# A change to a kernel

A Trainium2 kernel in raw Bass for eight cores. Each change is traced through the code before it is run; then its result is given, and at the end why.

## The reference

~~~python
import jax, jax.numpy as jnp
from jax import lax
import numpy as np
D_MODEL = 1024
BATCH = 8
SEQ = 8192
DEPTH = 1
DEC_BATCH = 16
DEC_SEQ = 32
PAST_LEN = 2048
CHUNK = 64
SGU_CHUNK = 128
N_SGU_HEADS = 4
SGU_WIDTH = D_MODEL // 2
SGU_HEAD_DIM = SGU_WIDTH // N_SGU_HEADS
N_CONV_GROUPS = 4
CONV_WIDTH = D_MODEL // 2
CONV_K = 3
MIX_WIDTH = SGU_WIDTH + CONV_WIDTH
IN_PROJ = 2 * SGU_WIDTH + 3 * CONV_WIDTH
N_MEM = 256
N_MEM_HEADS = 4
MEM_HEAD_DIM = D_MODEL // N_MEM_HEADS
D_FF = -(-8 * D_MODEL // (3 * 256)) * 256
ALPHA = (2.0 * DEPTH) ** 0.25
BETA = (8.0 * DEPTH) ** -0.25
LN_EPS = 1e-5
kernel_name = 'hybrid_sgu_shortconv_memxattn_step'
def _layernorm(x, g, b):
    xf = x.astype(jnp.float32)
    mu = jnp.mean(xf, axis=-1, keepdims=True)
    xc = xf - mu
    var = jnp.mean(jnp.square(xc), axis=-1, keepdims=True)
    return (xc * lax.rsqrt(var + LN_EPS) * g + b).astype(x.dtype)
def _chunk_mask(n):
    idx = jnp.arange(n) // CHUNK
    return idx[None, :] <= idx[:, None]
def _sgu_prompt(u, v, w_s, b_s):
    bsz, s = v.shape[0], v.shape[1]
    n = s // SGU_CHUNK
    w = jnp.where(_chunk_mask(SGU_CHUNK)[None], w_s, 0.0).astype(v.dtype)
    vc = v.reshape(bsz, n, SGU_CHUNK, N_SGU_HEADS, SGU_HEAD_DIM)
    mixed = jnp.einsum('hij,bnjhc->bnihc', w, vc) + b_s.T[None, None, :, :, None]
    return u * mixed.reshape(u.shape)
def _sgu_sample(u, v, w_s, b_s):
    t = v.shape[1]
    w = jnp.where(_chunk_mask(t)[None], w_s[:, :t, :t], 0.0).astype(v.dtype)
    mixed = jnp.einsum('hij,bjhc->bihc', w, v) + b_s[:, :t].T[None, :, :, None]
    return u * mixed
def _layer(x, conv_prev, mem_k, mem_v, sgu_fn,
           w_in, sgu_ln_g, sgu_ln_b, w_s, b_s, w_conv, w_out, ln_mix_g, ln_mix_b,
           w_q, w_mem_o, ln_mem_g, ln_mem_b,
           w_gate, w_up, w_down, ln_ffn_g, ln_ffn_b):
    bsz, s, _ = x.shape
    z = x @ w_in
    u, v, gb, gc, xin = jnp.split(
        z, np.cumsum([SGU_WIDTH, SGU_WIDTH, CONV_WIDTH, CONV_WIDTH]).tolist(), axis=-1)
    u = u.reshape(bsz, s, N_SGU_HEADS, SGU_HEAD_DIM)
    v = _layernorm(v.reshape(bsz, s, N_SGU_HEADS, SGU_HEAD_DIM), sgu_ln_g, sgu_ln_b)
    a_out = sgu_fn(u, v, w_s, b_s).reshape(bsz, s, SGU_WIDTH)
    cx = gc * xin
    cat = jnp.concatenate([conv_prev, cx], axis=1)
    conv = (cat[:, 0:s] * w_conv[0] + cat[:, 1:s + 1] * w_conv[1]
            + cat[:, 2:s + 2] * w_conv[2])
    conv_state = cat[:, -(CONV_K - 1):]
    b_out = gb * conv
    mix = jnp.concatenate([a_out, b_out], axis=-1) @ w_out
    x = _layernorm(ALPHA * x + mix, ln_mix_g, ln_mix_b)
    q = (x @ w_q).reshape(bsz, s, N_MEM_HEADS, MEM_HEAD_DIM)
    sc = jnp.einsum('bshd,bmhd->bhsm', q, mem_k).astype(jnp.float32) * (MEM_HEAD_DIM ** -0.5)
    p = jax.nn.softmax(sc, axis=-1).astype(x.dtype)
    o = jnp.einsum('bhsm,bmhd->bshd', p, mem_v).reshape(bsz, s, D_MODEL)
    x = _layernorm(ALPHA * x + o @ w_mem_o, ln_mem_g, ln_mem_b)
    f = (jax.nn.silu(x @ w_gate) * (x @ w_up)) @ w_down
    x = _layernorm(ALPHA * x + f, ln_ffn_g, ln_ffn_b)
    return x, conv_state, v
def setup_inputs(seed: int = 0) -> dict:
    key = jax.random.key(seed)
    ks = iter(jax.random.split(key, 40))
    nrm = lambda shape, scale: jax.random.normal(next(ks), shape, jnp.float32) * scale
    gain = lambda shape: 1.0 + nrm(shape, 0.01)
    L = DEPTH
    return {
        'x_prompt': nrm((BATCH, SEQ, D_MODEL), 1.0),
        'x_sample': nrm((DEC_BATCH, DEC_SEQ, D_MODEL), 1.0),
        'cache_mem_k': nrm((L, DEC_BATCH, N_MEM, N_MEM_HEADS, MEM_HEAD_DIM), 1.0),
        'cache_mem_v': nrm((L, DEC_BATCH, N_MEM, N_MEM_HEADS, MEM_HEAD_DIM), BETA),
        'state_conv': nrm((L, DEC_BATCH, CONV_K - 1, CONV_WIDTH), 1.0),
        'mem_prompt': nrm((BATCH, N_MEM, D_MODEL), 1.0),
        'w_in': nrm((L, D_MODEL, IN_PROJ), D_MODEL ** -0.5),
        'sgu_ln_g': gain((L, N_SGU_HEADS, SGU_HEAD_DIM)),
        'sgu_ln_b': nrm((L, N_SGU_HEADS, SGU_HEAD_DIM), 0.01),
        'w_s': nrm((L, N_SGU_HEADS, SGU_CHUNK, SGU_CHUNK), SGU_CHUNK ** -0.5),
        'b_s': gain((L, N_SGU_HEADS, SGU_CHUNK)),
        'w_conv': nrm((L, CONV_K, CONV_WIDTH), CONV_K ** -0.5),
        'w_out': nrm((L, MIX_WIDTH, D_MODEL), BETA * MIX_WIDTH ** -0.5),
        'ln_mix_g': gain((L, D_MODEL)),
        'ln_mix_b': nrm((L, D_MODEL), 0.01),
        'w_q': nrm((L, D_MODEL, D_MODEL), D_MODEL ** -0.5),
        'w_mem_k': nrm((L, D_MODEL, D_MODEL), D_MODEL ** -0.5),
        'w_mem_v': nrm((L, D_MODEL, D_MODEL), BETA * D_MODEL ** -0.5),
        'w_mem_o': nrm((L, D_MODEL, D_MODEL), BETA * D_MODEL ** -0.5),
        'ln_mem_g': gain((L, D_MODEL)),
        'ln_mem_b': nrm((L, D_MODEL), 0.01),
        'w_gate': nrm((L, D_MODEL, D_FF), D_MODEL ** -0.5),
        'w_up': nrm((L, D_MODEL, D_FF), D_MODEL ** -0.5),
        'w_down': nrm((L, D_FF, D_MODEL), BETA * D_FF ** -0.5),
        'ln_ffn_g': gain((L, D_MODEL)),
        'ln_ffn_b': nrm((L, D_MODEL), 0.01),
    }
def reference(x_prompt, x_sample, cache_mem_k, cache_mem_v, state_conv, mem_prompt,
              w_in, sgu_ln_g, sgu_ln_b, w_s, b_s, w_conv, w_out, ln_mix_g, ln_mix_b,
              w_q, w_mem_k, w_mem_v, w_mem_o, ln_mem_g, ln_mem_b,
              w_gate, w_up, w_down, ln_ffn_g, ln_ffn_b):
    hp, hs = x_prompt, x_sample
    bp = x_prompt.shape[0]
    mk_p, mv_p, cv_p, cv_s, sv_s = [], [], [], [], []
    for l in range(DEPTH):
        shared = (w_in[l], sgu_ln_g[l], sgu_ln_b[l], w_s[l], b_s[l], w_conv[l], w_out[l],
                  ln_mix_g[l], ln_mix_b[l], w_q[l], w_mem_o[l], ln_mem_g[l], ln_mem_b[l],
                  w_gate[l], w_up[l], w_down[l], ln_ffn_g[l], ln_ffn_b[l])
        mk = (mem_prompt @ w_mem_k[l]).reshape(bp, N_MEM, N_MEM_HEADS, MEM_HEAD_DIM)
        mv = (mem_prompt @ w_mem_v[l]).reshape(bp, N_MEM, N_MEM_HEADS, MEM_HEAD_DIM)
        pad = jnp.zeros((bp, CONV_K - 1, CONV_WIDTH), hp.dtype)
        hp, cp, _ = _layer(hp, pad, mk, mv, _sgu_prompt, *shared)
        hs, cs, vs = _layer(hs, state_conv[l], cache_mem_k[l], cache_mem_v[l], _sgu_sample, *shared)
        mk_p.append(mk); mv_p.append(mv); cv_p.append(cp); cv_s.append(cs); sv_s.append(vs)
    mem_k_prompt = jnp.stack(mk_p)
    mem_v_prompt = jnp.stack(mv_p)
    conv_prompt = jnp.stack(cv_p)
    conv_sample = jnp.stack(cv_s)
    sgu_v_sample = jnp.stack(sv_s)
    return (hp, hs, mem_k_prompt, mem_v_prompt, conv_prompt, conv_sample, sgu_v_sample)
~~~

## The kernel

This version passes the check below. Parts that the changes do not touch are left out, as marked.

~~~python
import contextlib
import numpy as np
import concourse.bass as bass
import concourse.mybir as mybir
from concourse.bass_utils import run_bass_kernel_spmd
F32 = mybir.dt.float32
BF16 = mybir.dt.bfloat16
AF = mybir.ActivationFunctionType
ALU = mybir.AluOpType
D = 1024
DFF = 2816
ALPHA = 2.0 ** 0.25
EPS = 1e-5
NCORES = 8
# ... lines 15 to 32 left out
        self.dma = dma
        self.stream = stream
        self.cnt = 0
class Sched:
# ... lines 37 to 40 left out
    def op(self, eng, fn, reads=(), writes=(), dma=None, extra_deps=()):
# ... lines 42 to 72 left out
    def emit(self, final_wait_eng="sync"):
# ... lines 74 to 98 left out
        with contextlib.ExitStack() as st:
            sems = {e: st.enter_context(nc.semaphore("s_" + e)) for e in COMPUTE}
            dsems = {s: st.enter_context(nc.semaphore("d_" + s)) for s in self.stream_cnt}
            block = st.enter_context(nc.Block())
            for e in QUEUES:
# ... lines 104 to 106 left out
                def body(eng, ops=ops, e=e):
                    waited = {}
                    dwaited = {}
                    for o in ops:
                        best, dmadeps = o.deps
                        for pe_, d in best.items():
                            if waited.get(pe_, 0) < d.sig:
                                eng.wait_ge(sems[pe_], d.sig)
                                waited[pe_] = d.sig
                        for s, c in dmadeps.items():
                            if dwaited.get(s, 0) < c:
# ... lines 118 to 120 left out
                        if o.dma:
# ... lines 122 to 124 left out
                    if e == final_wait_eng:
                        for s, c in self.stream_cnt.items():
                            if dwaited.get(s, 0) < c:
                                eng.wait_ge(dsems[s], c)
# ... lines 129 to 144 stand in the diff
        tab["gu%d" % j] = 4096
    for h in range(2):
        for p, nk in enumerate((8, 8, 6)):
            tab["d%d%d" % (h, p)] = nk * 512
    return tab
SMP = ("q0", "q1", "sk", "sv", "mo0", "mo1")
def sample_tile(NT):
    return min(6, NT - 2)
# ... lines 153 to 164 stand in the diff
        if t < NT - 1:
            sa += ["in_v"]
        sb += ["gu%d" % j for j in range(11)]
        if t < NT - 1:
            sb += DN
        if t + 1 == ST:
            sb += ["mo0", "mo1"]
    return sa + DN[:4], sb + DN[4:]
def build(NT, debug=False):
    nc = bass.Bass("TRN2", target_bir_lowering=False)
    SEQ = NT * 512
# ... lines 176 to 208 left out
    ST = sample_tile(NT)
    with contextlib.ExitStack() as st:
        def T(name, shape, dt):
            return st.enter_context(nc.sbuf_tensor(name, shape, dt))
        rings = [[T("ringA%d" % i, [128, 4096], BF16) for i in range(NA)], [T("ringB%d" % i, [128, 4096], BF16) for i in range(NB)]]
        xbuf = [T("xbuf%d" % i, [128, 4, D], F32) for i in range(2)]
        F = [T("feat%d" % i, [128, 8, 512], BF16) for i in range(2)]
        F1 = T("F1", [128, 8, 512], BF16)
        hT = T("hT", [128, NKF, 512], BF16)
# ... lines 218 to 220 left out
        lng = [T("lng%d" % i, [128, D], F32) for i in range(3)]
# ... lines 222 to 226 left out
        wT = T("wT", [128, 4, 128], BF16)
# ... lines 228 to 252 left out
        S = Sched(nc)
        op = S.op
        B = {}
        def buf(name, excl=False):
            if name not in B:
                B[name] = Buf(name, excl)
            return B[name]
        b_bank = [buf("bank%d" % i, True) for i in range(8)]
        b_rings = [[buf("ringA%d" % i) for i in range(NA)], [buf("ringB%d" % i) for i in range(NB)]]
        b_hT = [buf("hT%d" % i) for i in range(NKF)]
        b_hTs = [buf("hTs%d" % i) for i in range(NKF)]
        b_F1 = [[buf("F1_%d_%d" % (c, s)) for s in range(4)] for c in range(8)]
        b_F1s = [buf("F1s_%d" % c) for c in range(8)]
        clock = [0]
        zone = [range(8)]
        pairs = [(0, 2, 4, 6)]
# ... lines 269 to 292 left out
            turn["row"] += 1
            return row[i], buf("row%d" % i)
        def mm(out, lhsT, rhs, start, stop, reads, writes):
# ... lines 296 to 301 stand in the diff
            s.x, s.bx = xbuf[t % 2][:, j, :], buf("xb%d_%d" % (t % 2, j))
            cols = slice(j * 128, (j + 1) * 128)
# ... lines 304 to 309 stand in the diff
            s.yst = "yst%d_%d" % (t % 2, j)
            s.sample = False
            return s
        def sample_sub():
            s = Sub()
            s.j, s.SP = 4, 64
            s.x, s.bx = xs_sb[:, :], buf("xs_sb")
# ... lines 317 to 322 stand in the diff
            s.yst = "ysts"
            s.sample = True
            return s
        op("gpsimd", lambda e: e.memset(ident[:], 0.0), writes=[buf("ident")])
        op("gpsimd", lambda e: e.affine_select(out=ident[:], in_=ident[:], compare_op=ALU.not_equal, fill=1.0,
                                                base=0, pattern=[[-1, 128]], channel_multiplier=1),
# ... lines 329 to 336 stand in the diff
        op("scalar", lambda e: e.dma_start(out=wst[:, 0:512], in_=wsT), writes=[b_wst], dma="c_ws")
        op("scalar", lambda e: e.dma_start(out=ws2[32:64, 0:512], in_=wsT[0:32, :]), writes=[b_ws2], dma="c_w2")
        op("scalar", lambda e: e.dma_start(out=cs_sb[:].rearrange("p a b -> p (a b)"), in_=cst), writes=[buf("cs_sb")], dma="c_cs")
        op("scalar", lambda e: e.dma_start(out=bsb[:].rearrange("p a b -> p (a b)"), in_=b_s[0:1, :].to_broadcast([128, 512])),
           writes=[buf("bsb")], dma="c_bs")
        def load_ln(i):
            op("scalar", lambda e: e.dma_start(out=lng[i][:], in_=ln_g[i][0:1, :].to_broadcast([128, D])),
               writes=[buf("lng%d" % i)], dma="c_lg%d" % i)
            op("scalar", lambda e: e.dma_start(out=lnb[i][:], in_=ln_b[i][0:1, :].to_broadcast([128, D])),
               writes=[buf("lnb%d" % i)], dma="c_lb%d" % i)
        def load_sample():
            op("scalar", lambda e: e.dma_start(out=xs_sb[:], in_=xs), writes=[buf("xs_sb")], dma="c_xs")
            op("gpsimd", lambda e: e.dma_start(out=FXs[:].rearrange("p a b -> p (a b)"), in_=xsT), writes=[buf("FXs")], dma="xsT")
        wst3 = wst[:, 0:512].rearrange("p (h i) -> p h i", h=4)
        op("vector", lambda e: e.tensor_copy(out=wT[:], in_=wst3), reads=[b_wst], writes=[buf("wT")])
# ... lines 352 to 358 left out
        def gating_bias():
# ... lines 360 to 363 left out
            for h in range(4):
                op("vector", lambda e, h=h: e.scalar_tensor_tensor(out=bss[:, h, :], in0=bk2[:, h * 32:(h + 1) * 32], scalar=cs_sb[:, h, 8:9],
                                                                   in1=bsb[:, h, 0:32], op0=ALU.mult, op1=ALU.add),
                   reads=[bb2, buf("cs_sb"), buf("bsb")], writes=[buf("bss")])
            for h in range(4):
                op("vector", lambda e, h=h: e.scalar_tensor_tensor(out=bsb[:, h, :], in0=bk[:, h * 128:(h + 1) * 128], scalar=cs_sb[:, h, 8:9],
                                                                   in1=bsb[:, h, :], op0=ALU.mult, op1=ALU.add),
# ... lines 371 to 375 left out
        def cast_ahead(n):
            if n in frow:
                r = frow[n]
                op("gpsimd", lambda e: e.dma_start(out=fsc[r], in_=skd if n == "sk" else svd), writes=[buf("fsc%d" % r)], dma="y_" + n)
            else:
# ... lines 381 to 386 stand in the diff
            while loaded[q] <= min(upto, len(seqs[q]) - 1):
                i = loaded[q]
                loaded[q] += 1
# ... lines 390 to 395 stand in the diff
                       reads=[buf("fsc%d" % r)], writes=[bt], dma="r" + sn)
                    continue
                r, nv = prow[n], tab[n]
                uses = sum(x.count(n) for x in seqs)
                times[n] = times.get(n, 0) + 1
                first = min(TURN.get(n, 1), uses)
                if times[n] <= first and n not in early:
                    op("gpsimd", lambda e, tile=tile, r=r, nv=nv: e.dma_start(out=tile[:, 0:nv], in_=wpk[r, :, 0:nv]),
                       writes=[bt], dma="p" + sn)
                    if times[n] == first and uses > first and n[:2] != "mo":
                        back[q, i] = lambda tile=tile, r=r, nv=nv, bt=bt, sn=sn: op(
                            "sync", lambda e: e.dma_start(out=wsc[r, :, 0:nv], in_=tile[:, 0:nv]),
                            reads=[bt], writes=[buf("wsc%d" % r)], dma="w" + sn)
                    continue
                op("sync", lambda e, tile=tile, r=r, nv=nv: e.dma_start(out=tile[:, 0:nv], in_=wsc[r, :, 0:nv]),
                   reads=[buf("wsc%d" % r)], writes=[bt], dma="r" + sn)
        def use_piece(name, q=0, ahead=None):
            i = used[q]
            assert seqs[q][i] == name, (i, seqs[q][i], name)
            used[q] += 1
            if (q, i) in back:
                back.pop((q, i))()
# ... lines 418 to 427 stand in the diff
               writes=[buf("F%d_%d" % (i, j)) for j in range(4)], dma="xT%d" % i)
        def resid_half(s, bk, bb, half, li):
            sl = slice(half * 512, (half + 1) * 512)
            SP, j = s.SP, s.j
            bS = buf("st2_%d_%d" % (li, j))
            op("vector", lambda e: e.scalar_tensor_tensor(out=s.x[0:SP, sl], in0=s.x[0:SP, sl], scalar=ALPHA, in1=bk[0:SP, :],
                                                          op0=ALU.mult, op1=ALU.add), reads=[bb, s.bx], writes=[s.bx])
            op("vector", lambda e: e.bn_stats(out=st2[0:SP, li, j, half * 6:(half + 1) * 6], in_=s.x[0:SP, sl]),
               reads=[s.bx], writes=[bS])
        def ln_rstd(s, li):
            SP, j = s.SP, s.j
            bS, bM, bV, bR = [buf("%s_%d_%d" % (n, li, j)) for n in ("st2", "mv2", "ve2", "rs2")]
# ... lines 440 to 450 left out
        def ln_shift(s, li):
            SP, j = s.SP, s.j
            bR = buf("rs2_%d_%d" % (li, j))
# ... lines 454 to 472 left out
        def x_to_feat(s):
            to_feat(s.row, s.brow, s.SP, s.F0, [s.bF0])
        def proj_resid(s, pcs, src, b_src, li):
            SP = s.SP
            for half in range(2):
                rg, brg = pcs[half]
                brg = brg if isinstance(brg, list) else [brg]
                bk, bb = take()
                order = (0, 4, 1, 5, 2, 6, 7, 3) if li == 0 else range(8)
                for n, kc in enumerate(order):
                    mm(bk[0:SP, :], src[:, kc, :], rg[:, kc * 512:(kc + 1) * 512], n == 0, n == 7, [b_src[kc]] + brg, [bb])
                resid_half(s, bk, bb, half, li)
                give(bb)
            ln_full(s, li)
        def in_v(s, pc):
            rg, brg = pc
            SP, j = s.SP, s.j
            bk, bb = take()
            for kc in range(8):
                mm(bk[0:SP, :], s.FX[:, kc, :], rg[:, kc * 512:(kc + 1) * 512], kc == 0, kc == 7, [s.bFX, brg], [bb])
            s.vbank = bk, bb
        def v_stats(s):
            SP, j = s.SP, s.j
            bk, bb = s.vbank
            bS, bM, bV, bR, bN = [buf("%s_%d" % (n, j)) for n in ("st6", "mv4", "ve4", "rs4", "nm4")]
            for h in range(4):
                op("vector", lambda e, h=h: e.bn_stats(out=st6[0:SP, j, h, :], in_=bk[0:SP, h * 128:(h + 1) * 128]), reads=[bb], writes=[bS])
            for h in range(4):
                op("vector", lambda e, h=h: e.bn_aggr(out=mv4[0:SP, j, h, :], in_=st6[0:SP, j, h, :]), reads=[bS], writes=[bM])
            op("vector", lambda e: e.tensor_scalar(out=ve4[0:SP, j, :], in0=mv4[0:SP, j, :, 1], scalar1=EPS, scalar2=None, op0=ALU.add),
               reads=[bM], writes=[bV])
            op("gpsimd", lambda e: e.tensor_tensor(out=rs4[0:SP, j, :], in0=ve4[0:SP, j, :], in1=mhalf[0:SP, :], op=ALU.pow),
               reads=[bV, buf("mhalf")], writes=[bR])
        def v_norm(s):
            SP, j = s.SP, s.j
            bk, bb = s.vbank
            bM, bR, bN = [buf("%s_%d" % (n, j)) for n in ("mv4", "rs4", "nm4")]
            if not s.sample:
# ... lines 511 to 519 stand in the diff
            op("sync", lambda e: e.dma_start(out=g_[0:64, 0:512], in_=sgu_g[0:1, :].to_broadcast([64, 512])), writes=[bg], dma="c_g")
            op("sync", lambda e: e.dma_start(out=b_[0:64, 0:512], in_=sgu_b[0:1, :].to_broadcast([64, 512])), writes=[bb_], dma="c_b")
            for h in range(4):
                hs = slice(h * 128, (h + 1) * 128)
                op("vector", lambda e, h=h, hs=hs: e.tensor_scalar(out=n_[0:64, hs], in0=bk[0:64, hs], scalar1=mv4[0:64, j, h, 0:1],
                                                                   scalar2=rs4[0:64, j, h:h + 1], op0=ALU.subtract, op1=ALU.mult),
                   reads=[bb, bM, bR], writes=[bn])
            give(bb)
            op("scalar", lambda e: e.activation(out=v_ln_s[:], in_=n_[0:64, 0:512], func=AF.Copy), reads=[bn], writes=[buf("v_lns")])
            op("vector", lambda e: e.tensor_tensor(out=g_[0:64, 0:512], in0=n_[0:64, 0:512], in1=g_[0:64, 0:512], op=ALU.mult),
               reads=[bn, bg], writes=[bg])
            op("vector", lambda e: e.tensor_tensor(out=b_[0:64, 0:512], in0=g_[0:64, 0:512], in1=b_[0:64, 0:512], op=ALU.add),
               reads=[bg, bb_], writes=[bb_])
            op("sync", lambda e: e.dma_start(out=sv_o, in_=b_[0:64, 0:512]), reads=[bb_], dma="o_sv")
# ... lines 534 to 543 stand in the diff
            sg, bsg = take_scr()
            cx, bcx = take_scr()
            acc, bac = take_scr()
            us, bus = take_scr()
            op("vector", lambda e: e.scalar_tensor_tensor(out=sg[:, 0:512].rearrange("p (s i) -> p s i", s=4), in0=b0.rearrange("p (s i) -> p s i", s=4),
                                                          scalar=cs_sb[:, m, 7:8], in1=bsb[:, m:m + 1, :].to_broadcast([128, 4, 128]),
                                                          op0=ALU.mult, op1=ALU.add),
               reads=[bb0, buf("bsb"), buf("cs_sb")], writes=[bsg])
            for g in range(4):
                bk, bb = take()
                bks.append((bk, bb))
                for kc in range(8):
                    w = rg[:, kc * 512 + g * 128:kc * 512 + (g + 1) * 128]
                    mm(bk[:, :], w, FX[:, kc, :], kc == 0, kc == 7, bFX + [brg], [bb])
                    if smp:
                        mm(bs_[:, g * 64:(g + 1) * 64], w, FXs[:, kc, :], kc == 0, kc == 7, [buf("FXs"), brg], [bbs])
                if g == 0:
                    op("scalar", lambda e, bk=bk: e.activation(out=cx[:, 2:514], in_=bk, func=AF.Copy), reads=[bb], writes=[bcx])
            (bgc, bbgc), (bgb, bbgb), (bu, bbu) = bks[1:]
            op("scalar", lambda e: e.activation(out=us[:, 0:512], in_=bu, func=AF.Copy), reads=[bbu], writes=[bus])
            op("vector", lambda e: e.tensor_copy(out=cx[:, 0:2], in_=halo_p[:, m, :]), reads=[buf("halo_p")], writes=[bcx])
            op("vector", lambda e: e.tensor_tensor(out=cx[:, 2:514], in0=bgc, in1=cx[:, 2:514], op=ALU.mult),
               reads=[bbgc, bcx], writes=[bcx])
            op("vector", lambda e: e.tensor_scalar(out=acc[:, 0:512], in0=cx[:, 0:512], scalar1=cs_sb[:, m, 4:5], scalar2=None, op0=ALU.mult),
               reads=[bcx, buf("cs_sb")], writes=[bac])
            for q in (1, 2):
                op("vector", lambda e, q=q: e.scalar_tensor_tensor(out=acc[:, 0:512], in0=cx[:, q:q + 512], scalar=cs_sb[:, m, 4 + q:5 + q],
# ... lines 571 to 580 stand in the diff
            (s1, b1), (s2, b2), (s3, b3), (s4, b4) = [take_scr() for q in range(4)]
            xi_, us_, ac_, sg_ = s2[:, 0:64], s4[:, 0:64], s3[:, 0:64], s1[:, 0:64]
            op("scalar", lambda e: e.activation(out=xi_, in_=bs_[:, 0:64], func=AF.Copy), reads=[bbs], writes=[b2])
            op("scalar", lambda e: e.activation(out=us_, in_=bs_[:, 192:256], func=AF.Copy), reads=[bbs], writes=[b4])
# ... lines 585 to 588 left out
            op("vector", lambda e: e.tensor_tensor(out=cxs[:, :, 2:34], in0=v3(bs_[:, 64:128]), in1=v3(xi_), op=ALU.mult),
               reads=[bbs, b2], writes=[bcs])
            op("vector", lambda e: e.tensor_scalar(out=v3(ac_), in0=cxs[:, :, 0:32], scalar1=cs_sb[:, m, 4:5], scalar2=None, op0=ALU.mult),
# ... lines 592 to 608 left out
        def softmax_rows(s, pair, bb2, r0, r1):
            j = s.j
            bN, bD, bR = buf("nmx%d" % j), buf("den%d" % j), buf("rdn%d" % j)
# ... lines 612 to 623 left out
        def scores(s, pcs):
            pair, got = take(True)
            for (bk, bbk), (rg, brg) in zip(got, pcs):
                brg = brg if isinstance(brg, list) else [brg]
                for kc in range(8):
                    mm(bk[:, :], s.F0[:, kc, :], rg[:, kc * 512:(kc + 1) * 512], kc == 0, kc == 7, [s.bF0] + brg, [bbk])
            s.row, s.brow = take_row()
            bb2 = [b for a, b in got]
            softmax_rows(s, pair, bb2, 0, 128)
            give(*bb2)
        def p_to_feat(s):
            to_feat(s.row, s.brow, s.SP, s.F1, s.bF1)
        def sample_q(s):
            for n in range(2):
                rg, brg = use_piece("q%d" % n)
# ... lines 639 to 646 left out
        def sample_softmax(s):
            rg, brg = use_piece("sk", 0, 1)
# ... lines 649 to 660 left out
        def sample_o(s):
            rg, brg = use_piece("sv")
# ... lines 663 to 676 left out
        def gate_up(t, f, pc, smp):
            rg, brg = pc
# ... lines 679 to 693 left out
            sg, bsg = take_scr()
# ... lines 695 to 697 left out
            if smp:
                s1, b1 = take_scr()
# ... lines 700 to 721 left out
        def down_half(subs, half):
            was, zone[0] = zone[0], range(4)
            bks = [take() for s in subs[:4]]
            zone[0] = (7,)
            bks += [take() for s in subs[4:]]
            zone[0] = was
            def lazy():
                for p in range(3):
                    yield use_piece("d%d%d" % (half, p), 1)
            gen = down_mms(subs, bks, lazy())
            def d(n):
                for _ in range(n):
                    if next(gen) == NKF:
                        for s, (bk, bb) in zip(subs, bks):
                            down_resid(s, bk, bb, half)
                        if half == 0:
                            for s in subs:
                                down_stats(s, 0)
            return d
        def ln3_steps(s):
# ... lines 742 to 745 left out
            def c():
                ln_shift(s, 2)
                op("sync", lambda e: e.dma_start(out=s.y, in_=s.x[0:SP]), reads=[s.bx], dma=s.yst)
            return [a, lambda: ln_scale(s, 2), c]
        def skew(lists):
            out = []
            n = max([len(x) + i for i, x in enumerate(lists)] or [0])
            for k in range(n):
                for i, x in enumerate(lists):
                    if 0 <= k - i < len(x):
                        out.append(x[k - i])
            return out
        KT = hT[:, 0:4, :].rearrange("p a b -> p (a b)").rearrange("p (c m) -> p c m", c=8)
# ... lines 759 to 767 stand in the diff
                    m = q * 2 + i
                    for kc in range(8):
                        mm(bk[:, i * 256:(i + 1) * 256], rg[:, kc * 512 + m * 128:kc * 512 + (m + 1) * 128], memb[:, kc, :],
                           kc == 0, kc == 7, b_mem + [brg], [bb])
                c = n * 4 + q * 2
                sg, bsg = take_scr()
                op("scalar", lambda e, bk=bk, sg=sg: e.activation(out=sg[:, 0:512], in_=bk, func=AF.Copy), reads=[bb], writes=[bsg])
                op("vector", lambda e, bk=bk, c=c: e.tensor_copy(out=KT[:, c:c + 2, :], in_=bk.rearrange("p (c m) -> p c m", c=2)),
                   reads=[bb], writes=bKT)
                give(bb)
                op("sync", lambda e, sg=sg, c=c: e.dma_start(
# ... lines 779 to 785 stand in the diff
                for hh in range(2):
                    for dc in range(2):
                        o = (hh * 2 + dc) * 1024 + dm * 128
                        mm(bk[:, hh * 256:(hh + 1) * 256], rg[:, o:o + 128], KT[:, n * 4 + hh * 2 + dc, :], dc == 0, dc == 1,
                           bKT + [brg], [bb])
                op("scalar", lambda e, bk=bk, dm=dm: e.activation(out=dst[:, dm * 512:(dm + 1) * 512], in_=bk, func=AF.Copy, scale=1.0 / 16.0),
# ... lines 792 to 799 stand in the diff
                bk, bb = take()
                for dc in range(2):
                    kc = h * 2 + dc
                    mm(bk[:, :], KT[:, kc, mc * 128:(mc + 1) * 128], rg[:, kc * 512:(kc + 1) * 512], dc == 0, dc == 1,
                       bKT + [brg], [bb])
                op("scalar" if i % 2 else "vector",
                   (lambda e, bk=bk, i=i: e.activation(out=dst[:, i * 512:(i + 1) * 512], in_=bk, func=AF.Copy)) if i % 2 else
                   (lambda e, bk=bk, i=i: e.tensor_copy(out=dst[:, i * 512:(i + 1) * 512], in_=bk)),
# ... lines 808 to 869 stand in the diff
            if 1 < t < NT:
                steps += [lambda j=j: load_x(t, j) for j in range(4)]
            nf = [0]
# ... lines 873 to 876 left out
            def f(n=1, quiet=False):
                for _ in range(n):
                    if nf[0] == NKF:
                        return
                    if nf[0] % 2 == 0:
                        pcf[0] = use_piece("gu%d" % (nf[0] // 2), 1)
                    gate_up(t - 1, nf[0], pcf[0], smp_f)
                    nf[0] += 1
                    if not quiet:
                        step()
            if t == NT:
                x_to_feat(prev[2])
                x_to_feat(prev[3])
                f(NKF)
                while steps:
                    step()
                pcs = [use_piece(n, 0, 3) for n in DN[:4]] + [use_piece(n, 1) for n in DN[4:]]
                for s in prev:
                    for half in range(2):
                        bk, bb = take()
                        for k in down_mms([s], [(bk, bb)], pcs[half * 3:half * 3 + 3]):
                            pass
                        down_resid(s, bk, bb, half)
                        if half == 0:
                            down_stats(s, 0)
# ... lines 902 to 907 stand in the diff
            x_to_feat(prev[2])
            in_v(subs[0], pc)
            x_to_feat(prev[3])
            in_v(subs[1], pc)
            if smp_f:
                x_to_feat(prev[4])
            v_stats(subs[0])
            v_stats(subs[1])
            v_norm(subs[0])
            f(1, True)
            in_v(subs[2], pc)
            v_norm(subs[1])
            v_stats(subs[2])
            in_v(subs[3], pc)
# ... lines 922 to 938 left out
            if t == NT - 1:
                op("sync", lambda e: e.dma_start(out=cvp_o, in_=halo_p[:].rearrange("p a b -> p (a b)")), reads=[buf("halo_p")], dma="o_cp")
            if smp:
                op("sync", lambda e: e.dma_start(out=cvs_o, in_=halo_s[:].rearrange("p a b -> p (a b)")), reads=[buf("halo_s")], dma="o_cs")
            pc = [use_piece("out0"), use_piece("out1")]
            for j in range(4):
                proj_resid(subs[j], pc, subs[j].F1, subs[j].bF1, 0)
                f(2)
                if j:
                    x_to_feat(subs[j - 1])
            if smp:
                proj_resid(ss, pc, ss.F1, ss.bF1, 0)
# ... lines 951 to 958 stand in the diff
            scores(subs[0], pc)
            x_to_feat(subs[3])
            if smp:
                x_to_feat(ss)
            d(5)
            scores(subs[1], pc)
            d(6)
            p_to_feat(subs[0])
            scores(subs[2], pc)
            d(5)
            p_to_feat(subs[1])
            scores(subs[3], pc)
# ... lines 971 to 976 left out
            pc = [use_piece("vw0"), use_piece("vw1")]
# ... lines 978 to 998 left out
            done, prev = prev, subs + ([ss] if smp else [])
# ... lines 1000 to 1004 left out
    if NT not in _CACHE:
# ... lines 1006 to 1065 left out
def run(inputs, NT):
# ... lines 1067 to 1069 left out
    R = res.results
    y_prompt = np.stack([R[c]["y_prompt"] for c in range(NCORES)]).reshape(NCORES, NT * 512, D)
    y_sample = np.concatenate([R[c]["y_sample"].reshape(2, 32, D) for c in range(NCORES)], axis=0)
    mk = np.stack([R[c]["mem_k_prompt"].reshape(D, 256).T.reshape(256, 4, 256) for c in range(NCORES)])[None]
    mv = np.stack([R[c]["mem_v_prompt"].reshape(D, 256).T.reshape(256, 4, 256) for c in range(NCORES)])[None]
    cvp = np.stack([R[c]["conv_prompt"].reshape(128, 4, 2).transpose(2, 1, 0).reshape(2, 512) for c in range(NCORES)])[None]
    cvs = np.concatenate([R[c]["conv_sample"].reshape(128, 4, 4).transpose(2, 1, 0).reshape(2, 2, 512) for c in range(NCORES)], axis=0)[None]
    sv = np.concatenate([R[c]["sgu_v_sample"].reshape(2, 32, 4, 128) for c in range(NCORES)], axis=0)[None]
# ... lines 1078 to 1081 left out
~~~

## The check

Each version is built for the chip and then run in the instruction-level simulator with its race detector on. The run must end, and the outputs must be finite and agree with the reference within bounds. A version can fail by a data race, a semaphore race, a deadlock, NaN or inf, wrong values, a read of memory that it has not written, or a refusal by the build. The simulator fills memory that was never written with NaN and refuses most reads of bytes that still belong to an earlier tile.

## Change 1, to the kernel above

~~~diff
--- before.py
+++ after.py
@@ -129,16 +129,14 @@
                 getattr(block, e)(body)
 NKF = 22
 NA, NB = 4, 3
-TURN = {"in_v": 2, "out0": 2, "out1": 2}
-TURN.update({"in_c%d" % m: 2 for m in range(4)})
-TURN.update({"gu%d" % j: 2 for j in range(11)})
+TURN = {"gu%d" % j: 1 if j < 5 else 2 for j in range(11)}
 TURN.update({"d%d%d" % (h, p): 3 for h in range(2) for p in range(3)})
 DN = ["d%d%d" % (h, p) for h in range(2) for p in range(3)]
 def piece_table():
     tab = {"in_v": 4096}
     for m in range(4):
         tab["in_c%d" % m] = 4096
-    for nm in ("out", "q", "qT", "mo", "mk", "mv"):
+    for nm in ("out", "q", "qT", "mo", "mk", "mv", "fv"):
         for h in range(2):
             tab["%s%d" % (nm, h)] = 4096
     for j in range(11):
@@ -153,12 +151,13 @@
 def piece_plan(NT):
     ST = sample_tile(NT)
     sa = ["in_v"]
-    sb = []
+    sb = ["mk0", "mk1", "qT0", "qT1", "mv0", "mv1"]
     for t in range(NT):
-        sa += ["in_c%d" % m for m in range(4)] + ["out0", "out1"]
-        if t == 0:
-            sa += ["mk0", "mk1", "qT0", "qT1", "mv0", "mv1", "mo0", "mo1", "in_v"]
-            sb += ["gu%d" % j for j in range(11)] + (DN if NT > 1 else [])
+        if t != 1:
+            sa += ["in_c%d" % m for m in range(4)] + ["out0", "out1"]
+        if t < 2:
+            sa += ["in_v"] if t else ["mo0", "mo1", "fv0", "fv1"]
+            sb += ["gu%d" % j for j in range(11)] + DN + (["mo0", "mo1"] if t + 1 == ST else [])
             continue
         sa += ["qk0", "qk1"]
         sa += ["q0", "q1", "vw0", "vw1", "sk", "sv"] if t == ST else ["vw0", "vw1"]
@@ -296,6 +295,10 @@
             op("tensor", lambda e: e.matmul(out, lhsT=lhsT, rhs=rhs, start=start, stop=stop), reads=reads, writes=writes)
         class Sub:
             pass
+        def mixer(t):
+            if t == 1:
+                return hT[:, 12:20, :], [[b_hT[12 + c]] * 4 for c in range(8)]
+            return F1, b_F1
         def main_sub(t, j):
             s = Sub()
             s.j, s.SP = j, 128
@@ -304,6 +307,9 @@
             s.FX = s.F0 = F[t % 2][:, :, cols]
             s.bFX = s.bF0 = buf("F%d_%d" % (t % 2, j))
             s.F1, s.bF1 = F1[:, :, cols], [b_F1[c][j] for c in range(8)]
+            mix, bmix = mixer(t)
+            s.mix, s.bmix = mix[:, :, cols], [bmix[c][j] for c in range(8)]
+            s.v = [(mix[:, 4 + h, cols], bmix[4 + h][j]) for h in range(4)]
             s.hT, s.bhT = hT[:, :, cols], b_hT
             s.y = yp[t * 512 + j * 128:t * 512 + (j + 1) * 128, :]
             s.P, s.bP = Pf[j % 2][:, :], [buf("Pf%d" % (j % 2))]
@@ -317,6 +323,7 @@
             s.FX, s.bFX = FXs[:, :, :], buf("FXs")
             s.F0, s.bF0 = F0s[:, :, :], buf("F0s")
             s.F1, s.bF1 = F1s[:, :, :], b_F1s
+            s.mix, s.bmix = s.F1, s.bF1
             s.hT, s.bhT = hTs[:, :, :], b_hTs
             s.y = ys
             s.P, s.bP = Pf[0][0:64, :], [buf("Pf0")]
@@ -329,8 +336,8 @@
            reads=[buf("ident")], writes=[buf("ident")])
         op("gpsimd", lambda e: e.memset(mhalf[:], -0.5), writes=[buf("mhalf")])
         op("gpsimd", lambda e: e.memset(halo_p[:], 0.0), writes=[buf("halo_p")])
-        memb = rings[1][2][:, 0:2048].rearrange("p (k m) -> p k m", k=8)
-        b_mem = [b_rings[1][2]]
+        memb = lng[2][:].bitcast(BF16).rearrange("p (k m) -> p k m", k=8)
+        b_mem = [buf("lng2")]
         op("gpsimd", lambda e: e.memset(ones[:], 1.0), writes=[buf("ones")])
         wst, b_wst = take_scr()
         ws2, b_ws2 = take_scr()
@@ -381,6 +388,9 @@
                 r = prow[n]
                 early.add(n)
                 op("gpsimd", lambda e: e.dma_start(out=wsc[r], in_=wpk[r]), writes=[buf("wsc%d" % r)], dma="y_" + n)
+        def cast_ahead_for(t):
+            for n in {ST - 3: ("q0", "q1", "sk"), ST - 2: ("sv", "mo0", "mo1")}.get(t, ()) if ST > 3 else {ST - 1: SMP}.get(t, ()):
+                cast_ahead(n)
         loaded = [0, 0]
         used = [0, 0]
         def emit_ring_loads(q, upto):
@@ -390,6 +400,8 @@
                 n = seqs[q][i]
                 slot = i % (NA, NB)[q]
                 tile, bt, sn = rings[q][slot], b_rings[q][slot], "%s%d" % ("ab"[q], slot)
+                if n[:2] == "fv":
+                    continue
                 if n in frow:
                     r = frow[n]
                     op("sync", lambda e, tile=tile, r=r: e.dma_start(out=tile[:], in_=fsc[r]),
@@ -418,10 +430,10 @@
             emit_ring_loads(q, i + ((NA, NB)[q] - 2 + q if ahead is None else ahead))
             slot = i % (NA, NB)[q]
             return rings[q][slot], b_rings[q][slot]
-        def load_x(t, j):
+        def load_x(t, j, after=()):
             i = t % 2
             op("sync", lambda e: e.dma_start(out=xbuf[i][:, j, :], in_=xp[t * 512 + j * 128:t * 512 + (j + 1) * 128, :]),
-               writes=[buf("xb%d_%d" % (i, j))] + ([buf("vwst%d" % (j // 2))] if t == 1 else []), dma="x%d_%d" % (i, j))
+               writes=[buf("xb%d_%d" % (i, j))], dma="x%d_%d" % (i, j), extra_deps=after)
         def load_xT(t):
             i = t % 2
             op("gpsimd", lambda e: e.dma_start(out=F[i][:].rearrange("p a b -> p (a b)"), in_=xT[t]),
@@ -511,9 +523,9 @@
                 op("vector", lambda e: e.scalar_tensor_tensor(out=nm4[:, j, :], in0=mv4[:, j, :, 0], scalar=-1.0, in1=rs4[:, j, :],
                                                               op0=ALU.mult, op1=ALU.mult), reads=[bM, bR], writes=[bN])
                 for h in range(4):
-                    op("scalar", lambda e, h=h: e.activation(out=F1[:, 4 + h, j * 128:(j + 1) * 128], in_=bk[:, h * 128:(h + 1) * 128],
+                    op("scalar", lambda e, h=h: e.activation(out=s.v[h][0], in_=bk[:, h * 128:(h + 1) * 128],
                                                              func=AF.Identity, scale=rs4[:, j, h:h + 1], bias=nm4[:, j, h:h + 1]),
-                       reads=[bb, bR, bN], writes=[b_F1[4 + h][j]])
+                       reads=[bb, bR, bN], writes=[s.v[h][1]])
                 give(bb)
                 return
             (n_, bn), (g_, bg), (b_, bb_) = take_scr(), take_scr(), take_scr()
@@ -534,10 +546,11 @@
         def in_c(t, m, pc, smp):
             rg, brg = pc
             FX, bFX = F[t % 2], [buf("F%d_%d" % (t % 2, j)) for j in range(4)]
+            mix, bmix = mixer(t)
             b0, bb0 = take()
             for j in range(4):
-                mm(b0[:, j * 128:(j + 1) * 128], F1[:, 4 + m, j * 128:(j + 1) * 128], wT[:, m, :], True, True,
-                   [b_F1[4 + m][j], buf("wT")], [bb0])
+                mm(b0[:, j * 128:(j + 1) * 128], mix[:, 4 + m, j * 128:(j + 1) * 128], wT[:, m, :], True, True,
+                   [bmix[4 + m][j], buf("wT")], [bb0])
             bks = []
             if smp:
                 bs_, bbs = take()
@@ -571,10 +584,10 @@
                                                                    in1=acc[:, 0:512], op0=ALU.mult, op1=ALU.add),
                    reads=[bcx, bac, buf("cs_sb")], writes=[bac])
             op("vector", lambda e: e.tensor_copy(out=halo_p[:, m, :], in_=cx[:, 512:514]), reads=[bcx], writes=[buf("halo_p")])
-            op("vector", lambda e: e.tensor_tensor(out=F1[:, 4 + m, :], in0=bgb, in1=acc[:, 0:512], op=ALU.mult),
-               reads=[bbgb, bac], writes=b_F1[4 + m])
-            op("vector", lambda e: e.tensor_tensor(out=F1[:, m, :], in0=sg[:, 0:512], in1=us[:, 0:512], op=ALU.mult),
-               reads=[bsg, bus], writes=b_F1[m])
+            op("vector", lambda e: e.tensor_tensor(out=mix[:, 4 + m, :], in0=bgb, in1=acc[:, 0:512], op=ALU.mult),
+               reads=[bbgb, bac], writes=bmix[4 + m])
+            op("vector", lambda e: e.tensor_tensor(out=mix[:, m, :], in0=sg[:, 0:512], in1=us[:, 0:512], op=ALU.mult),
+               reads=[bsg, bus], writes=bmix[m])
             give(bb0, *[bb for bk, bb in bks])
             if not smp:
                 return
@@ -759,9 +772,9 @@
         bKT = b_hT[0:4]
         flat = lambda a: a.rearrange("p a b -> p (a b)")
         qk_st = [(flat(hT[:, 4 + 8 * n:12 + 8 * n, :]), b_hT[4 + 8 * n:12 + 8 * n]) for n in range(2)]
-        vw_st = [(flat(xbuf[1][:, 2 * n:2 * n + 2, :]).bitcast(BF16), [buf("vwst%d" % n)]) for n in range(2)]
+        vw_st = []
         def mem_proj(pn, dsto, n):
-            rg, brg = use_piece("%s%d" % (pn, n))
+            rg, brg = use_piece("%s%d" % (pn, n), 1)
             for q in range(2):
                 bk, bb = take()
                 for i in range(2):
@@ -779,7 +792,7 @@
                     out=dsto[c * 128:(c + 2) * 128, :].rearrange("(c p) m -> p c m", p=128), in_=sg[:, 0:512].rearrange("p (c m) -> p c m", c=2)),
                    reads=[bsg], dma="o_kv_" + bsg.name)
         def fold_q(n):
-            rg, brg = use_piece("qT%d" % n)
+            rg, brg = use_piece("qT%d" % n, 1)
             dst, bd = qk_st[n]
             for dm in range(8):
                 bk, bb = take()
@@ -792,8 +805,8 @@
                    reads=[bb], writes=[bd[dm]])
                 give(bb)
             op("sync", lambda e: e.dma_start(out=fsc[n], in_=dst), reads=bd, writes=[buf("fsc%d" % n)], dma="fs%d" % n)
-        def fold_o(n):
-            rg, brg = use_piece("mo%d" % n)
+        def fold_o(n, pc):
+            rg, brg = pc
             dst, bd = vw_st[n]
             for i in range(8):
                 h, mc = i // 2, i % 2
@@ -808,62 +821,87 @@
                    reads=[bb], writes=bd)
                 give(bb)
             op("sync", lambda e: e.dma_start(out=fsc[2 + n], in_=dst), reads=bd, writes=[buf("fsc%d" % (2 + n))], dma="fs%d" % (2 + n))
+        def last_mm():
+            return [S.q["tensor"][-1]]
         load_xT(0)
-        emit_ring_loads(0, 2)
+        emit_ring_loads(0, 0)
+        load_xT(1)
+        emit_ring_loads(0, 3)
         op("gpsimd", lambda e: e.dma_start(out=memb, in_=memT.rearrange("p (k m) -> p k m", k=8)), writes=b_mem, dma="mem")
+        emit_ring_loads(1, 1)
         gating_bias()
-        pc = use_piece("in_v")
-        for j in range(4):
-            vs = [main_sub(0, j)] if j == 0 else vs + [main_sub(0, j)]
-            in_v(vs[j], pc)
-            v_stats(vs[j])
-            if j:
-                v_norm(vs[j - 1])
-        v_norm(vs[3])
+        s0, s1 = [[main_sub(t, j) for j in range(4)] for t in range(2)]
+        pc = use_piece("in_v", 0, 3)
+        both = s0 + s1
+        for i, s in enumerate(both):
+            in_v(s, pc)
+            v_stats(s)
+            if i:
+                v_norm(both[i - 1])
+        v_norm(both[7])
+        load_ln(0)
         for m in range(4):
-            in_c(0, m, use_piece("in_c%d" % m), False)
-            if m == 0:
-                load_ln(0)
-                for j in range(4):
-                    load_x(0, j)
-        pc = [use_piece("out0"), use_piece("out1")]
-        subs = [main_sub(0, j) for j in range(4)]
-        for j in range(4):
-            proj_resid(subs[j], pc, subs[j].F1, subs[j].bF1, 0)
-            if j > 1:
-                x_to_feat(subs[j - 2])
+            pc = use_piece("in_c%d" % m, 0, 3)
+            for t in range(2):
+                in_c(t, m, pc, False)
+                if m == t:
+                    for j in range(4):
+                        load_x(t, j, last_mm())
+        emit_ring_loads(1, 2)
+        pc = [use_piece("out0", 0, 3), use_piece("out1", 0, 3)]
+        def out(s):
+            proj_resid(s, pc, s.mix, s.bmix, 0)
+        out(s0[0])
+        out(s0[1])
+        out(s0[2])
+        x_to_feat(s0[0])
+        out(s0[3])
+        x_to_feat(s0[1])
         mem_proj("mk", mk_o, 0)
-        x_to_feat(subs[2])
+        x_to_feat(s0[2])
+        out(s1[0])
+        x_to_feat(s0[3])
         mem_proj("mk", mk_o, 1)
-        x_to_feat(subs[3])
+        out(s1[1])
         load_ln(1)
         fold_q(0)
+        x_to_feat(s1[0])
+        out(s1[2])
+        x_to_feat(s1[1])
+        out(s1[3])
+        x_to_feat(s1[2])
         fold_q(1)
         zone[0] = range(4, 8)
-        scores(subs[0], qk_st)
-        scores(subs[1], qk_st)
+        scores(s0[0], qk_st)
+        x_to_feat(s1[3])
+        scores(s0[1], qk_st)
         mem_proj("mv", mv_o, 0)
-        p_to_feat(subs[0])
-        scores(subs[2], qk_st)
-        p_to_feat(subs[1])
+        p_to_feat(s0[0])
+        scores(s0[2], qk_st)
+        p_to_feat(s0[1])
         mem_proj("mv", mv_o, 1)
-        scores(subs[3], qk_st)
-        p_to_feat(subs[2])
-        zone[0] = range(8)
-        fold_o(0)
-        p_to_feat(subs[3])
-        fold_o(1)
-        load_xT(1)
-        emit_ring_loads(1, 1)
+        scores(s0[3], qk_st)
+        p_to_feat(s0[2])
+        pc = [use_piece("mo%d" % n) for n in range(2)]
+        for n in range(2):
+            tile, bt = use_piece("fv%d" % n)
+            vw_st.append((tile[:, :], [bt]))
+        fold_o(0, pc[0])
+        p_to_feat(s0[3])
+        fold_o(1, pc[1])
+        pairs[0] = (0, 2)
         for j in range(4):
-            proj_resid(subs[j], vw_st, subs[j].F1, subs[j].bF1, 1)
-            if j > 1:
-                x_to_feat(subs[j - 2])
+            proj_resid(s0[j], vw_st, s0[j].F1, s0[j].bF1, 1)
+            if j:
+                p_to_feat(s1[j - 1])
+            scores(s1[j], qk_st)
+            if j:
+                x_to_feat(s0[j - 1])
+        p_to_feat(s1[3])
         load_ln(2)
-        for j in range(4):
-            load_x(1, j)
         load_sample()
-        prev, done = subs, []
+        zone[0], pairs[0] = range(8), (0, 2, 4, 6)
+        prev, done = s0, []
         for t in range(1, NT + 1):
             smp, smp_f = t == ST, t == ST + 1
             steps = skew([ln3_steps(s) for s in done])
@@ -902,6 +940,21 @@
                     for g in ln3_steps(s):
                         g()
                 break
+            if t == 1:
+                x_to_feat(prev[3])
+                f(4)
+                for j in range(4):
+                    proj_resid(s1[j], vw_st, s1[j].F1, s1[j].bF1, 1)
+                    f(3)
+                    if j in (1, 2):
+                        x_to_feat(s1[j - 1])
+                f(NKF)
+                load_xT(2)
+                cast_ahead_for(t)
+                for half in range(2):
+                    down_half(prev, half)(NKF)
+                done, prev = prev, s1
+                continue
             subs = [main_sub(t, j) for j in range(4)]
             ss = sample_sub() if smp else None
             pc = use_piece("in_v")
@@ -951,8 +1004,7 @@
             f(NKF)
             if t < NT - 1:
                 load_xT(t + 1)
-            for n in {ST - 3: ("q0", "q1", "sk"), ST - 2: ("sv", "mo0", "mo1")}.get(t, ()) if ST > 3 else {ST - 1: SMP}.get(t, ()):
-                cast_ahead(n)
+            cast_ahead_for(t)
             d = down_half(prev, 0)
             zone[0], pairs[0] = (6,) if smp_f else (6, 7), (4,)
             pc = [use_piece("qk0"), use_piece("qk1")]
~~~

### Trace

1. The hunks, in order.
 - `TURN` drops `in_v`, `in_c*` and `out*` to the default 1, and gives `gu0..gu4` 1.
 - `piece_table` gains `fv0`, `fv1`.
 - `piece_plan` moves `mk/qT/mv` to ring B, shortens ring A for t = 0 and t = 1, and adds `fv0/fv1` to ring A.
 - `mixer(t)` puts tile 1's mix in `hT[:, 12:20, :]`; `s.mix`, `s.bmix` and `s.v` follow it.
 - `memb` moves from ring B slot 2 to `lng[2]` viewed as BF16.
 - `cast_ahead_for` wraps an existing loop.
 - `emit_ring_loads` skips `fv`; `load_x` takes `after` and loses the `vwst` buffers.
 - `v_norm` and `in_c` use `mix`.
 - `vw_st` becomes a list filled from ring A slots; `mem_proj` and `fold_q` draw from ring 1; `fold_o` takes its piece as an argument.
 - The prologue handles tiles 0 and 1 together, and the main loop has a branch for t = 1.

2. `memb` in `lng[2]`. It holds 1024 F32 per partition, which is 2048 BF16, and 8 × 256 = 2048. Could `load_ln(2)` overwrite it early? Its last reader is `mem_proj("mk", mk_o, 1)`, and `load_ln(2)` comes after all the `proj_resid(s0[j], vw_st, ...)` calls, writing `buf("lng2")`, the same name as `b_mem`. This closes.

3. Does tile 1's mix in `hT[:, 12:20]` collide with the folded Q? `qk_st[1]` is `hT[:, 12:20, :]` with `b_hT[12:20]`. `fold_q(1)` is emitted after `out(s1[3])`, the last reader of the mix. `fold_q(0)` writes `hT` 4 to 11, and `KT` is 0 to 3; neither meets the mix. The names are the same `b_hT` objects, so order is tracked. At t = 1, `f(4)` overwrites `hT` only after every `scores(s1[j], qk_st)`. It closes on the emission order.

4. F1 shared between s0's mix, s0's P and s1's P. `p_to_feat(s0[0])` comes after `out(s0[3])`. In the joint loop, `p_to_feat(s1[j - 1])` follows `proj_resid(s0[j], ...)`, so column block j-1 has been read. At t = 1 `proj_resid(s1[j], vw_st, s1[j].F1, ...)` reads the rest. No fault here.

5. Ring B, slots i % 3: mk0 0, mk1 1, qT0 2, qT1 0, mv0 1, mv1 2. The default look-ahead there is 3 - 2 + 1 = 2, so using piece i loads up to i + 2, whose slot is that of piece i - 1. Each of these pieces is finished inside its own call before the next `use_piece`, so the look-ahead destroys nothing.

6. Ring A by index. `sa` starts with `in_v` 0; t = 0 adds `in_c0..3` 1 to 4, `out0` 5, `out1` 6, `mo0` 7, `mo1` 8, `fv0` 9, `fv1` 10; t = 1 adds `in_v` 11; t = 2 begins with `in_c0` 12, `in_c1` 13. Slots i % 4 are: `in_v` 0; `in_c0` 1, `in_c1` 2, `in_c2` 3, `in_c3` 0; `out0` 1, `out1` 2; `mo0` 3, `mo1` 0; `fv0` 1, `fv1` 2; `in_v` 3; `in_c0` 0; `in_c1` 1.

7. The first part, with look-ahead 3. `use_piece("in_c0", 0, 3)` loads up to 4, slot 0, after all eight `in_v` calls are emitted. `in_c1` loads `out0` into slot 1 after `in_c0` served both tiles. `in_c3` loads `mo0` (7) into slot 3, after `in_c2`. `out0` loads `mo1` (8) into slot 0, after `in_c3`. `out1`, i = 6, reaches 9, which is `fv0` and is skipped by `if n[:2] == "fv": continue`, so `out0` in slot 1 survives. This stretch is sound.

8. The fold stretch. The code is:
 `pc = [use_piece("mo%d" % n) for n in range(2)]`, then `tile, bt = use_piece("fv%d" % n)` for n = 0, 1, then `fold_o(0, pc[0])`, `p_to_feat(s0[3])`, `fold_o(1, pc[1])`.
 No `ahead` is given, so the look-ahead for q = 0 is 4 - 2 + 0 = 2. `mo0`, i = 7, reaches 9; `mo1`, i = 8, reaches 10; both targets are `fv` and are skipped. `fv0`, i = 9, calls `emit_ring_loads(0, 11)`; `loaded[0]` is 11, so index 11 is emitted. It is `in_v` in slot 3, the slot of `mo0`, and no `fold_o` has been emitted yet. `fv1`, i = 10, reaches 12 and loads `in_c0` into slot 0, the slot of `mo1`.

9. Can something prevent those loads? The `continue` covers names that begin with `fv` only. For `in_v` at index 11, `times` is 2 and `TURN.get("in_v", 1)` is 1, so `first` is 1, and the load goes to `op("sync", ... tile[:, 0:nv], in_=wsc[r, :, 0:nv] ...)` with `writes=[bt]`. Its `wsc` row was written by the `back` entry popped at the first `use_piece("in_v", 0, 3)`. The data is therefore finite weights. `in_c0` takes the same path for any NT that has a tile t = 2.

10. Is this a race, or an ordered overwrite? The load declares the write of ring slot 3, and `fold_o(0, pc[0])` then declares a read of the same buffer through `bKT + [brg]`. In program order the read depends on the newer load. The printed wait emission in `body` puts a `wait_ge` before it. So the matmuls read `in_v` weights in place of `mo0`, properly ordered, and `fold_o(1, ...)` reads `in_c0` in place of `mo1`. The Trainium skill warns that DMAs through one engine are not ordered by the queue, but here the declared dependencies carry the order.

11. Where the wrong product goes. `vw_st` should hold V times `w_mem_o` for each head; it holds V times columns of `w_in`. It feeds `proj_resid(s0[j], vw_st, ..., 1)` and the same call for s1, and it is stored to `fsc[2 + n]`, from which `vw0` and `vw1` are read on later tiles. All of `y_prompt` passes through it, and a swapped random weight matrix is no rounding difference. Values stay finite because the slots hold real weights and layer norm follows.

12. Remaining places. `in_c1` (13) reaches slot 1 only at the next `use_piece("in_v")`, i = 11, in tile 2, after `vw_st` was last read at t = 1. Operands stay legal: the mix is BF16 in SBUF, and `fold_o` writes SBUF from PSUM with ScalarE and VectorE. The host packing that would show how `fv` in `piece_table` is treated is left out.

13. Forecast: the build and simulation should run through, with the ring slots of `mo0` and `mo1` overwritten by `in_v` and `in_c0` on every schedule before `fold_o` reads them. The first failure should be finite but wrong prompt outputs at the comparison.

Verdict before the run: it gives wrong values (chance of passing: 4 in 100).

### Result

The version gave wrong values.

~~~text
output 0 (8, 8192, 1024): relative error 6.495e-02 (under 2e-2 is asked for); farthest at (0, 6422, 921): 1.7412399053573608 for 2.3282690048217773
output 1 (16, 32, 1024): relative error 2.314e-03 (under 2e-2 is asked for); farthest at (10, 18, 802): 1.192930817604065 for 1.1803706884384155
output 2 (1, 8, 256, 4, 256): relative error 2.348e-03 (under 2e-2 is asked for); farthest at (0, 3, 254, 2, 6): 0.6281509399414062 for 0.6158917546272278
output 3 (1, 8, 256, 4, 256): relative error 2.348e-03 (under 2e-2 is asked for); farthest at (0, 3, 72, 1, 79): -1.4556676149368286 for -1.448356032371521
output 4 (1, 8, 2, 512): relative error 3.399e-03 (under 2e-2 is asked for); farthest at (0, 3, 1, 25): -3.282771587371826 for -3.262133836746216
output 5 (1, 16, 2, 512): relative error 3.362e-03 (under 2e-2 is asked for); farthest at (0, 10, 0, 322): 3.0965702533721924 for 3.0687975883483887
output 6 (1, 16, 32, 4, 128): relative error 2.360e-03 (under 2e-2 is asked for); farthest at (0, 6, 0, 3, 96): 0.6337595582008362 for 0.6454485058784485
~~~

## Trying a fix

Steps 8 to 10 found it: `in_v` (11) and `in_c0` (12) enter the slots of `mo0` and `mo1` before `fold_o`. Output 0's 6.495e-02 fits; outputs 1 to 6 stay under 2e-2. A repair must delay both loads past their `fold_o` calls.

~~~diff
--- before.py
+++ after.py
@@ -885,9 +885,10 @@
         pc = [use_piece("mo%d" % n) for n in range(2)]
         for n in range(2):
-            tile, bt = use_piece("fv%d" % n)
+            tile, bt = use_piece("fv%d" % n, 0, 1 - n)
             vw_st.append((tile[:, :], [bt]))
         fold_o(0, pc[0])
         p_to_feat(s0[3])
         fold_o(1, pc[1])
+        emit_ring_loads(0, 12)
         pairs[0] = (0, 2)
         for j in range(4):
~~~

Both `fv` calls now stop at index 10, so slots 3 and 0 keep `mo0` and `mo1` until both folds are emitted; the loads of 11 and 12 then wait for those matmuls. Index 13 still waits for tile 2. A row reused too early in the joint loop could be hidden, since the row count is left out, but the farthest error at token 6422, in tile 12, speaks against damage confined to tiles 0 and 1. Chance of passing: 91 in 100.

The patched version passed the check.

The run confirms the repair: with `mo0` and `mo1` kept until both folds are emitted, all outputs pass; the patched version was not run on a chip. It cures the fault and keeps the change's joint prologue. By the printed code the changed look-ahead of the `fv` calls removes the fault. The added `emit_ring_loads(0, 12)` only emits loads 11 and 12 before the next `use_piece("in_v")` would. The two edits were tested together, so the run proves neither alone.

## Why change 1 failed

The load that refills a ring slot may be emitted only after the last use of its piece is emitted. The tracked order cannot help here, since it makes a fold wait for the newer load. The rule comes from `slot = i % (NA, NB)[q]` together with the look-ahead of `use_piece`. Before the change `fold_o` called `use_piece` itself and consumed each `mo` piece before the next call.

A chip would be harmed too: the emitted program puts the wrong weights in those slots. Not run.

The trace in hindsight. The forecast was right. Step 8 decided it.

Step 2 is false: "Its last reader is `mem_proj("mk", mk_o, 1)`". `mem_proj` also reads `memb` in the `mv` calls, so the last reader is `mem_proj("mv", mv_o, 1)`; `load_ln(2)` is still emitted after it, so the overwrite stays closed.

Step 10 takes the tracked order from dependency code that is left out, and step 11 takes the `vw0`/`vw1` rows from a left-out mapping. The finite wrong values and the pass of the patched version agree with step 10, and the error in tile 12 supports step 11.

To carry over. When a change keeps a ring piece in use across later fetches, add each call's look-ahead, default or given, to its index, and check modulo the ring size that no load lands in the slot of a piece still to be read.
